# A change to a kernel

A Trainium2 kernel in Tile. Each change is traced through the code before it is run; then its result is given, and at the end why.

## The inputs

From the reference program:

~~~python
D_MODEL = 2048
BATCH = 1
SEQ = 512
DEPTH = 1
DEC_BATCH = 8
DEC_SEQ = 1
PAST_LEN = 4096
PAGE_SIZE = 128
HEAD_DIM = 128
A_Q_HEADS = 8
A_KV_HEADS = 2
A_GQA = A_Q_HEADS // A_KV_HEADS
A_WINDOW = 128
B_GROUPS = ((128, 1), (512, 4), (2048, 16))
B_HEADS_PER_GROUP = 4
N_B_GROUPS = len(B_GROUPS)
B_HEADS = N_B_GROUPS * B_HEADS_PER_GROUP
BAND_BLOCK = 128
A_Q_W = A_Q_HEADS * HEAD_DIM
A_KV_W = A_KV_HEADS * HEAD_DIM
B_W = B_HEADS * HEAD_DIM
B_OUT_W = B_HEADS_PER_GROUP * HEAD_DIM
IN_SPLITS = (A_Q_W, A_KV_W, A_KV_W, B_W, B_W, B_W, D_MODEL, D_MODEL)
N_IN = sum(IN_SPLITS)
N_ALIBI_HEADS = A_Q_HEADS + B_HEADS
ATTN_SCALE = HEAD_DIM ** -0.5
PEER_HEADS = 8
PEER_NKEYS = 128
PEER_EXPERTS = PEER_NKEYS * PEER_NKEYS
PEER_DKEY = 128
PEER_TOPK = 16
PEER_CHUNK = 128
NORM_EPS = 1e-6
NEG_INF = -1e30
kernel_name = 'hybrid_swa_sink_dilated_peer_step'
_drawn_inputs = setup_inputs
def setup_inputs(seed: int = 0) -> dict:
    key = jax.random.key(seed)
    ks = jax.random.split(key, 24)
    def nrm(k, shape, scale):
        return jax.random.normal(k, shape, jnp.float32) * scale
    def gain(k, shape):
        return 1.0 + 0.02 * jax.random.normal(k, shape, jnp.float32)
    la = min(A_WINDOW, PAST_LEN)
    l1, l2, l3 = (min(w, PAST_LEN) for w, _ in B_GROUPS)
    return {
        'x_prompt': nrm(ks[0], (BATCH, SEQ, D_MODEL), 1.0),
        'x_sample': nrm(ks[1], (DEC_BATCH, DEC_SEQ, D_MODEL), 1.0),
        'cache_a_kv': nrm(ks[2], (DEPTH, DEC_BATCH, la, 2, A_KV_HEADS, HEAD_DIM), 1.0),
        'cache_b1_kv': nrm(ks[3], (DEPTH, DEC_BATCH, l1, 2, B_HEADS_PER_GROUP, HEAD_DIM), 1.0),
        'cache_b2_kv': nrm(ks[4], (DEPTH, DEC_BATCH, l2, 2, B_HEADS_PER_GROUP, HEAD_DIM), 1.0),
        'cache_b3_kv': nrm(ks[5], (DEPTH, DEC_BATCH, l3, 2, B_HEADS_PER_GROUP, HEAD_DIM), 1.0),
        'norm1_w': gain(ks[6], (DEPTH, D_MODEL)),
        'w_in': nrm(ks[7], (DEPTH, D_MODEL, N_IN), D_MODEL ** -0.5),
        'q_norm_a': gain(ks[8], (DEPTH, HEAD_DIM)),
        'k_norm_a': gain(ks[9], (DEPTH, HEAD_DIM)),
        'sink_a': nrm(ks[10], (DEPTH, A_Q_HEADS), 0.5),
        'q_norm_b': gain(ks[11], (DEPTH, HEAD_DIM)),
        'k_norm_b': gain(ks[12], (DEPTH, HEAD_DIM)),
        'w_branch_a': nrm(ks[13], (DEPTH, A_Q_W, D_MODEL), A_Q_W ** -0.5),
        'w_branch_b': nrm(ks[14], (DEPTH, B_OUT_W, D_MODEL), B_OUT_W ** -0.5),
        'w_out': nrm(ks[15], (DEPTH, D_MODEL, D_MODEL), D_MODEL ** -0.5),
        'norm2_w': gain(ks[16], (DEPTH, D_MODEL)),
        'peer_wq': nrm(ks[17], (DEPTH, D_MODEL, PEER_HEADS * PEER_DKEY), D_MODEL ** -0.5),
        'peer_subkeys': nrm(ks[18], (DEPTH, 2, PEER_NKEYS, PEER_DKEY // 2), (PEER_DKEY // 2) ** -0.5),
        'peer_u': nrm(ks[19], (DEPTH, PEER_EXPERTS, D_MODEL), D_MODEL ** -0.5),
        'peer_v': nrm(ks[20], (DEPTH, PEER_EXPERTS, D_MODEL), PEER_HEADS ** -0.5),
    }
def setup_inputs(seed=0):
    import zlib
    import numpy as np
    out = dict(_drawn_inputs(seed))
    spreads = {}
    factors = {'norm1_w': 2.776,
     'q_norm_a': 4.624,
     'k_norm_a': 3.571,
     'q_norm_b': 6.299,
     'k_norm_b': 4.288,
     'sink_a': 8.0,
     'norm2_w': 4.433}
    for name, (base, spread) in spreads.items():
        noise = np.random.default_rng([zlib.crc32(name.encode()), seed]).standard_normal(out[name].shape)
        drawn = base * np.exp(spread * noise) if base else spread * noise
        out[name] = __import__('jax').numpy.asarray(drawn.astype(out[name].dtype))
    for name, factor in factors.items():
        out[name] = (out[name] * factor).astype(out[name].dtype)
    return out
~~~

## The kernel

This version passes the check below. Parts that the changes do not touch are left out, as marked.

~~~python
from collections import deque
from contextlib import ExitStack
import numpy as np
import concourse.bass as bass
import concourse.bacc as bacc
import concourse.tile as tile
from concourse import mybir
from concourse.bass_utils import run_bass_kernel_spmd
import concourse._compat as _compat
def _warn_once_fixed(msg, *args, **kwargs):
    pass
_compat.warn_once_per_call_stack = _warn_once_fixed
_compat.log.warn_once_per_call_stack = _warn_once_fixed
F32 = mybir.dt.float32
F32R = mybir.dt.float32r
BF16 = mybir.dt.bfloat16
U32 = mybir.dt.uint32
I32 = mybir.dt.int32
AF = mybir.ActivationFunctionType
OP = mybir.AluOpType
AX = mybir.AxisListType
PSUM = bass.MemoryType.PSUM
DRAM = bass.MemoryType.DRAM
P = 128
SEQ, DB = 512, 8
T = SEQ + DB
TH = T // 2
D = 2048
KC = D // P
HD = 128
NA, NKV, NG, NJ = 8, 2, 3, 4
DIL = (1, 4, 16)
EPS = 1e-6
SCALE = HD ** -0.5
BIG = 1e32
SLOPES = [float(np.float32(2.0) ** np.float32(-8.0 * i / 20)) for i in range(1, 21)]
PH, NK, TOPK = 8, 128, 16
ND, NS = 392, 128
TT, NTT = 128, 5
TILES = [(ND, NS)] + [(i * (ND // 4), ND // 4) for i in range(4)]
GC, NGC = 28, 14
KA = 12
NEXP = 128
GRP = 4
INLINE = {g * GRP + i for g in range(NEXP // GRP) for i in ((0, 2) if g % 4 else (0,))}
SPILLED = [i for i in range(NEXP) if i not in INLINE]
NSPILL = len(SPILLED)
TICK = 16
NACT = 3
COPY_EVERY = 9
WB = 3
MANUAL = ('PE', 'SP')
HALF = 44
NCB = 6
NGB = 3
PACE = 3.1
LEAD = 4
C_ID, C_IO, C_N1, C_N2, C_QK, C_SK, C_SR, C_MK, C_END = 0, 128, 256, 272, 288, 292, 300, 301, 317
def _tables():
    q = np.arange(128)[:, None]
    j = np.arange(256)[None]
    d1 = (q - j + 128).astype(np.float32)
    t1 = np.where((d1 >= 0) & (d1 <= 128), d1, np.float32(BIG))
    d4 = q - np.arange(128)[None]
    t2 = np.where(d4 >= 0, 4 * d4, BIG)
    t3 = np.where((d4 >= 0) & (d4 % 4 == 0), 4 * d4, BIG)
    return np.concatenate([t1, t2, t3], 1).astype(np.float32)
def _sample_bias():
    out = np.zeros((64, 512), np.float32)
    step = (128 - np.arange(128)).astype(np.float32)
    for r in range(64):
        kv, g = r // 32, r % 4
        out[r, :128] = -np.float32(SLOPES[kv * 4 + g]) * step
    for r in range(32):
        for g in range(NG):
            out[r, 128 + g * 128:256 + g * 128] = -np.float32(SLOPES[8 + g * 4 + r // 8]) * (step * DIL[g])
    return out
def _layout(a):
    f = {k: np.asarray(v) for k, v in a.items()}
    o = {}
    x = np.concatenate([f["x_prompt"].reshape(SEQ, D), f["x_sample"].reshape(DB, D)], 0)
    o["xT"] = x.T.reshape(KC, P, T).transpose(1, 0, 2)
    o["win"] = f["w_in"][0].reshape(KC, P, 80, P).transpose(2, 1, 0, 3)
    o["wba"] = f["w_branch_a"][0].reshape(8, P, 8, 2, P).transpose(2, 1, 3, 0, 4)
    o["wbb"] = f["w_branch_b"][0].reshape(4, P, 4, 4, P).transpose(2, 1, 3, 0, 4)
    o["wout"] = f["w_out"][0].reshape(KC, P, KC, P).transpose(2, 1, 0, 3)
    o["wq"] = f["peer_wq"][0].reshape(KC, P, PH, P).transpose(2, 1, 0, 3)
    o["uT"] = f["peer_u"][0].reshape(NEXP, P, KC, P).transpose(0, 3, 2, 1)
    o["un"] = f["peer_u"][0]
    o["vn"] = f["peer_v"][0]
    o["v"] = f["peer_v"][0].reshape(NEXP // GRP, GRP, P, 4, 2, 256).transpose(0, 3, 2, 4, 1, 5)
    sk = np.zeros((P, 256), np.float32)
    for c in range(2):
        sk[c * 64:(c + 1) * 64, c * 128:(c + 1) * 128] = f["peer_subkeys"][0, c].T
    o["sk"] = sk
    caches = [f["cache_a_kv"][0], f["cache_b1_kv"][0], f["cache_b2_kv"][0], f["cache_b3_kv"][0]]
    ks, vs = [], []
    for c, dil in zip(caches, (1,) + DIL):
        sub = c[:, ::dil]
        k, v = sub[:, :, 0], sub[:, :, 1]
        if len(ks):
            k, v = v, k
        for l, x, axes in ((ks, k, (3, 2, 0, 1)), (vs, v, (1, 2, 0, 3))):
            l.append(x.transpose(axes).reshape(P, -1, 16, P).transpose(1, 0, 2, 3))
    o["kS"] = np.concatenate(ks[:1] + vs[1:], 0)
    o["vS"] = np.concatenate(vs[:1] + ks[1:], 0)
    for i, c in enumerate(caches):
        o[f"c{i}"] = c.reshape(DB, c.shape[1], -1)
    cst = np.zeros((P, C_END), np.float32)
    cst[:, C_ID:C_ID + 128] = np.eye(128, dtype=np.float32)
    cst[:, C_IO:C_IO + 128] = np.arange(128, dtype=np.float32)[None]
    cst[:, C_N1:C_N1 + 16] = f["norm1_w"][0].reshape(16, P).T
    cst[:, C_N2:C_N2 + 16] = f["norm2_w"][0].reshape(16, P).T
    for i, n in enumerate(("q_norm_a", "k_norm_a", "q_norm_b", "k_norm_b")):
        cst[:, C_QK + i] = f[n][0]
    cst[:, C_SK:C_SK + 8] = f["sink_a"][0][None]
    cst[:64, C_SR] = np.broadcast_to(f["sink_a"][0].reshape(2, 1, 4), (2, 8, 4)).reshape(64)
    cst[:64, C_MK:C_MK + 16] = np.arange(64)[:, None] // 4 == np.arange(16)
    o["cst"] = cst
# ... lines 120 to 122 left out
_OUTS = {
# ... lines 124 to 131 left out
    "s3": (DB, 2048, 2 * NJ * HD),
}
def _plan():
    p = [("win", 8 + i) for i in range(4)] + [("win", i) for i in range(8)]
    for j in range(NJ):
        for g in range(NG):
            p += [("win", b + g * 4 + j) for b in (12, 24, 36)]
    p += [("win", 48 + i) for i in range(32)]
    for c in range(0, KC, 2):
        p.append(("wba", c // 2))
        if c % 4 == 0:
            p.append(("wbb", c // 4))
    p += [("wout", i) for i in range(KC)] + [("wq", i) for i in range(PH)]
    p += [("uT", i) for i in SPILLED]
    for g in range(NEXP // GRP):
        p += [("uT", i) for i in range(g * GRP + (g > 0), min(NEXP, g * GRP + GRP + 1)) if i in INLINE]
        p += [("v", (g, q)) for q in range(4)]
    return p
def _program(tc, I, O):
    nc = tc.nc
    V, A, PE, G_, S_ = nc.vector, nc.scalar, nc.tensor, nc.gpsimd, nc.sync
    perm = ExitStack()
    perm.enter_context(tc.manual_schedule(engines={getattr(mybir.EngineType, e) for e in MANUAL}))
    cp = perm.enter_context(tc.tile_pool(name="cp", bufs=1))
    wp = perm.enter_context(tc.tile_pool(name="wp", bufs=2))
    tp = perm.enter_context(tc.tile_pool(name="tp", bufs=3))
    dp = perm.enter_context(tc.tile_pool(name="dp", bufs=1, space=DRAM))
    mmp = perm.enter_context(tc.tile_pool(name="mmp", bufs=2, space=PSUM))
    cst = cp.tile([P, C_END], F32, name="cst")
    A.dma_start(cst, I["cst"])
    ident = cst[:, C_ID:C_ID + 128]
    iota = cst[:, C_IO:C_IO + 128]
    ones = cp.tile([P, P], F32, name="ones")
    V.memset(ones, 1.0)
    onesR = cp.tile([P, P], F32R, name="onesR")
    V.tensor_copy(onesR, ones)
    epst = cp.tile([P, 1], F32, name="epst")
    V.memset(epst, EPS)
    wqk = cp.tile([P, 4], F32, name="wqk")
    rstd = cp.tile([P, 2, TH], F32, name="rstd")
    osm = cp.tile([P, 12, DB], F32, name="osm")
    eg = cp.tile([P, 2, P], F32, name="eg")
    def slot(tag, dt, chunks=KC):
        return cp.tile([P, chunks, T], dt, name=tag, tag=tag)
    def halves(dt):
        a, b = slot("S1a", dt, 8), slot("S1b", dt, 8)
        return lambda k: (a if k < 8 else b)[:, k % 8]
    def parts(dt):
        a, b = slot("S0", dt, KA), slot("S0g", dt, KC - KA)
        return lambda k: a[:, k] if k < KA else b[:, k - KA]
    def whole(t):
        return lambda k: t[:, k]
    def v2(ap):
        return ap.rearrange("p (h t) -> p h t", h=2)
    def tmp0():
        return tp.tile([P, T], F32, name="t0", bufs=2)
    def tmp1():
        return tp.tile([P, T], F32, name="t1", bufs=2)
    XH = parts(F32R)
    XL = halves(F32R)
    sg_d = dp.tile([2, KC, P, T], F32, name="sg_d")
    st_d = dp.tile([NJ, 2, 2, SEQ], F32, name="st_d")
    q_d = dp.tile([96, P], F32, name="q_d")
    p_d = dp.tile([96, P], F32, name="p_d")
    o_d = dp.tile([12, P, SEQ], F32, name="o_d")
    act_d = dp.tile([NSPILL, P, ND], F32, name="act_d")
    g_d = dp.tile([NGC, P, NK, GC], F32, name="g_d")
    clock = {"n": 0}
    first, active, queue = deque(), deque(), deque()
    def soon(f, lag=1):
        first.append((clock["n"] + lag, f))
    def step():
        while len(active) < NACT and queue:
            active.append(queue.popleft())
        if active:
            g = active.popleft()
            try:
                next(g)
                active.append(g)
            except StopIteration:
                step()
    def tick():
        clock["n"] += 1
        if clock["n"] % COPY_EVERY == 0:
            emit_copy()
        if first and first[0][0] <= clock["n"]:
            first.popleft()[1]()
        else:
            step()
    def drain(all_=True):
        while first:
            first.popleft()[1]()
        while all_ and (active or queue):
            step()
    copies = []
    for ci in (3, 2, 1, 0):
        L = I[f"c{ci}"].shape[1]
        for b in range(DB):
            for r in range(1, L, 256):
                copies.append((ci, b, r, min(L, r + 256)))
    def emit_copy():
        if copies:
            ci, b, r0, r1 = copies.pop()
            S_.dma_start(O[f"s{ci}"][b, r0 - 1:r1 - 1, :], I[f"c{ci}"][b, r0:r1, :])
    def load(src):
        raw = wp.tile([P, 2048], F32, name="wr", bufs=2)
        S_.dma_start(raw, src)
        return raw
    plan = _plan()
    ahead = {}
    def split(key, parts=False):
# ... lines 243 to 245 left out
        raw = wp.tile([P, 2048], F32, name="wr", bufs=2)
        S_.dma_start(raw[:, :1024] if parts else raw, src[:, :1024] if parts else src)
        out = []
        def rest():
            S_.dma_start(raw[:, 1024:], src[:, 1024:])
        def half():
            i = len(out)
            r = raw[:, i * 1024:(i + 1) * 1024]
            h = wp.tile([P, 1024], F32R, name="wh", bufs=WB)
            A.activation(h, r, AF.Copy)
            l = wp.tile([P, 1024], F32R, name="wl", bufs=WB)
            V.tensor_tensor(l, r, h, op=OP.subtract)
            out.append((h, l))
        half()
        return out, half, rest
    def stream(key):
        w, half, _ = ahead.pop(key) if key in ahead else split(key)
        if len(w) < 2:
            half()
        late.clear()
        i = pos["i"]
        assert plan[i] == key, (plan[i], key)
        pos["i"] += 1
        if i + 1 < len(plan) and i:
            nw = split(plan[i + 1])
            ahead[plan[i + 1]] = nw
            late.append((cnt["m"] + HALF, nw))
        return w
    late = []
    pos = {"i": 0}
    def psum_mm():
        return mmp.tile([P, 2, 512], F32, name="mm")
    cnt = {"m": 0, "t": 0}
    def pick(w, c):
        wt, c = divmod(c, 1024)
        return w[wt][0][:, c:c + P], w[wt][1][:, c:c + P]
    def terms(outs, items, begin=True, end=True):
        n = len(items)
        for i, (wh, wl, yh, yl) in enumerate(items):
            for a, (u, y) in enumerate(((wh, yh), (wh, yl), (wl, yh))):
                for ps, lo, hi in outs:
                    PE.matmul(ps, u, y[lo >= ND][:, lo % ND:hi - lo + lo % ND] if isinstance(y, tuple) else y[:, lo:hi],
                              start=(begin and i == 0 and a == 0), stop=(end and i == n - 1 and a == 2))
                    cnt["m"] += (hi - lo) / TH
                    if late and cnt["m"] >= late[0][0]:
                        w, half, _ = late.pop()[1]
                        if len(w) < 2:
                            half()
                    while cnt["m"] >= (cnt["t"] + 1) * TICK:
                        cnt["t"] += 1
                        tick()
    def cut(ps):
        return [(ps[:, h, :TH], h * TH, h * TH + TH) for h in range(2)]
    def dot3(ps, w, x, ks=range(KC), w0=0):
        terms(ps if isinstance(ps, list) else cut(ps),
              [pick(w, w0 + i * P) + (x[0](k), x[1](k)) for i, k in enumerate(ks)])
    at = ExitStack()
    pa = at.enter_context(tc.tile_pool(name="pa", bufs=4, space=PSUM))
    n1 = ExitStack()
    n1s = n1.enter_context(tc.tile_pool(name="n1", bufs=1))
    xr = [n1s.tile([P, 2, T], F32, name=f"xr{i}") for i in range(8)]
    xsq = n1s.tile([P, 2, T], F32, name="xsq")
    def rms(src, ps):
        for h in range(2):
            PE.matmul(ps[h], ones, src[:, h * TH:(h + 1) * TH], start=True, stop=True)
        for h in range(2):
            A.activation(rstd[:, h], ps[h], AF.Ln, bias=epst, scale=1.0 / D)
        A.activation(rstd, rstd, AF.Exp, scale=-0.5)
# ... lines 314 to 316 left out
        ps = psum_mm()
        pre[c] = cut(ps)
    fw = [split(plan[0], True)]
    def norm_part(i):
        for k in range(2):
            kk = i * 2 + k
            w1 = cst[:, C_N1 + kk:C_N1 + kk + 1]
            A.activation(XH(kk), xr[i][:, k], AF.Copy, scale=w1)
            V.scalar_tensor_tensor(XL(kk), xr[i][:, k], w1, XH(kk), op0=OP.mult, op1=OP.subtract)
        if i == 0:
            A.activation(xsq, xr[0], AF.Square)
        else:
            s = n1s.tile([P, 2, T], F32, name="sq", bufs=2)
            A.activation(s, xr[i], AF.Square)
            G_.tensor_tensor(xsq, xsq, s, op=OP.add)
    def first_part(t, k):
        terms(pre[8 + t], [pick(fw[t][0], k * P) + (XH(k), XL(k))], k == 0, k == KC - 1)
# ... lines 334 to 362 left out
    rps = [pa.tile([P, 512], F32, name="a")[:, :TH] for _ in range(2)]
    pre[10] = [(pa.tile([P, 512], F32, name="a")[:, :TH], h * TH, h * TH + TH) for h in range(2)]
    def start_attention():
# ... lines 366 to 368 left out
        qk = at.enter_context(tc.tile_pool(name="qk", bufs=4))
        sp = at.enter_context(tc.tile_pool(name="sp", bufs=1))
        tab = sp.tile([P, 512], F32, name="tab")
        S_.dma_start(tab, I["tab"])
        sbias = sp.tile([64, 512], F32, name="sbias")
        S_.dma_start(sbias, I["sbias"])
        qs = sp.tile([P, 160], F32, name="qs")
        kn = sp.tile([P, 112], F32, name="kn")
        vn = sp.tile([P, 112], F32, name="vn")
    def proj(c):
        z = tmp0()
        if c in pre:
            for h, (ps, _, _) in enumerate(pre.pop(c)):
                V.tensor_tensor(v2(z)[:, h], ps, rstd[:, h], op=OP.mult)
        else:
            w = stream(("win", c))
            ps = psum_mm()
            dot3(ps, w, xw)
            V.tensor_tensor(v2(z), ps[:, :, :TH], rstd, op=OP.mult)
        return z
    def normed(c, wcol, name, bufs, then):
# ... lines 390 to 392 left out
        sH = sp.tile([P, T], F32R, name="sH", bufs=2)
        sL = sp.tile([P, T], F32R, name="sL", bufs=2)
        A.activation(sH, sq, AF.Copy)
        G_.tensor_tensor(sL, sq, sH, op=OP.subtract)
        def rest():
            rs = sp.tile([P, 2, TH], F32, name="rs", bufs=2)
            for h in range(2):
                m = pa.tile([P, 512], F32, name="a")
                PE.matmul(m[:, :TH], onesR, sH[:, h * TH:(h + 1) * TH], start=True, stop=False)
                PE.matmul(m[:, :TH], onesR, sL[:, h * TH:(h + 1) * TH], start=False, stop=True)
                A.activation(rs[:, h], m[:, :TH], AF.Ln, bias=epst, scale=1.0 / HD)
            A.activation(rs, rs, AF.Exp, scale=-0.5)
            n = qk.tile([P, T], F32, name=name, bufs=bufs)
            V.scalar_tensor_tensor(v2(n), v2(z), wcol, rs, op0=OP.mult, op1=OP.mult)
            then(n)
        soon(rest, 3)
    def q_head(c, wi, qcols, then):
        def got(n):
            V.tensor_copy(qcols, n[:, SEQ:])
            then(n)
        normed(c, wqk[:, wi:wi + 1], "q", 9, got)
    def k_head(c, wi, kcols, out, h, then):
        def got(n):
            V.tensor_copy(kcols, n[:, SEQ:])
            W = out.shape[-1]
            G_.dma_start(out[0, h], n[:, SEQ - W:SEQ])
            then(n)
        normed(c, cst[:, C_QK + wi:C_QK + wi + 1], "k", 5, got)
    def v_head(c, vcols, out, h, then, classes=False):
        z = proj(c)
        V.tensor_copy(vcols, z[:, SEQ:])
        W = out.shape[-1]
        G_.dma_start(out[1, h], z[:, SEQ - W:SEQ])
        def rest():
            pt = pa.tile([P, 512], F32, name="a")
            for b in range(4):
                PE.transpose(pt[:, b * P:(b + 1) * P], by4(z, b) if classes else z[:, b * P:(b + 1) * P], ident)
            r = qk.tile([P, 4, HD], F32, name="vr", bufs=5)
            A.activation(r, pt.rearrange("p (b d) -> p b d", b=4), AF.Copy)
            then(r)
        soon(rest, 2)
    def by4(x, r):
        return x[:, :SEQ].rearrange("p (i r) -> p r i", r=4)[:, r]
    def scores(S, off, q, k, b, k0, nk, table, slope):
        ps = pa.tile([P, 512], F32, name="a")
        PE.matmul(ps[:, :nk], q[:, b * P:(b + 1) * P], k[:, k0:k0 + nk], start=True, stop=True)
        V.scalar_tensor_tensor(S[:, off:off + nk], table, -slope, ps[:, :nk], op0=OP.mult, op1=OP.add)
    def flip(S, i, n):
        m = min(4, n - i)
        pt = pa.tile([P, 512], F32, name="a")
        for t in range(m):
            PE.transpose(pt[:, t * P:(t + 1) * P], S[:, (i + t) * P:(i + t + 1) * P], ident)
        A.activation(S[:, i * P:(i + m) * P], pt[:, :m * P], AF.Copy)
    def pv(h, b, S, vblocks):
        op = pa.tile([P, 512], F32, name="a")
        for i, v in enumerate(vblocks):
            PE.matmul(op[:, :P], v, S[:, i * P:(i + 1) * P], start=(i == 0), stop=(i == len(vblocks) - 1))
        o = sp.tile([P, P], F32, name="oe", bufs=4)
        V.tensor_copy(o, op[:, :P])
        G_.dma_start(o_d[h, :, b * P:(b + 1) * P], o)
    def attn_a(h, b, c):
# ... lines 454 to 457 left out
        S = sp.tile([P, 256], F32, name="SA", bufs=NACT)
# ... lines 459 to 461 left out
        st = sp.tile([P, 4], F32, name="st", bufs=4)
# ... lines 463 to 478 left out
    def attn_b(j, q, k, vr):
# ... lines 480 to 482 left out
        S0 = sp.tile([P, 4, 256], F32, name="S0b", bufs=2)
        S1 = sp.tile([P, 4, 256], F32, name="S1b", bufs=2)
# ... lines 485 to 489 left out
        for r in (0, 2):
            ps = pa.tile([P, 512], F32, name="a")
# ... lines 492 to 500 left out
        st = [sp.tile([P, 2, 4], F32, name=f"st{x}", bufs=2) for x in range(2)]
        so = [sp.tile([P, 2, 4], F32, name=f"so{x}", bufs=2) for x in range(2)]
# ... lines 503 to 517 left out
        for x, S in enumerate((S0, S1)):
            f = sp.tile([P, 3, 4], F32, name=f"sf{x}", bufs=2)
# ... lines 520 to 542 left out
        op = pa.tile([P, 512], F32, name="a")
# ... lines 544 to 551 left out
        o = sp.tile([P, SEQ], F32, name="ob", bufs=2)
# ... lines 553 to 557 left out
    def setter(c, key, n=1):
        def f(t):
            c[key] = t
        return f
# ... lines 562 to 573 left out
        def ready(n, h=h, kv=kv):
            c = {"q": n, "k": ca[kv]["k"], "v": ca[kv]["v"]}
            for b in range(4):
                queue.append(attn_a(h, b, c))
        q_head(h, 0, qsa[:, kv, :, g], ready)
    OK = [O["kb0"], O["kb1"], O["kb2"]]
# ... lines 580 to 584 left out
            def put(lst, g):
                def f(t):
                    lst[g] = t
                return f
            def last(t, g=g, j=j, qq=qq, kk=kk, vv=vv):
                vv[g] = t
                if g == NG - 1:
                    queue.append(attn_b(j, qq, kk, vv))
# ... lines 593 to 595 left out
    def new_rows():
        pr = pa.tile([P, 512], F32, name="a")
        PE.transpose(pr[:112, 0:128], kn, ident)
        PE.transpose(pr[:112, 128:256], vn, ident)
        nr = sp.tile([112, 256], F32, name="nr")
# ... lines 601 to 609 left out
    def sample():
        sT = sp.tile([P, 160], F32, name="sT")
        pq = pa.tile([P, 512], F32, name="a")
        PE.transpose(pq[:96, :P], qs[:, 64:], ident)
        qr = sp.tile([96, P], F32, name="qr")
        V.tensor_copy(qr, pq[:96, :P])
        G_.dma_start(q_d, qr)
        def fetch(src, i):
            x = qk.tile([P, T], F32, name="q", bufs=9)[:, :512]
            A.dma_start(x, I[src][i // 4][:, (i % 4) * 4:(i % 4) * 4 + 4].rearrange("p a b -> p (a b)"))
            return x
        def group_a(src, cols, dst):
            xs = [fetch(src, i) for i in range(4)]
            for _ in range(4):
                yield
            for i, x in enumerate(xs):
                ps = pa.tile([P, 512], F32, name="a")
                PE.matmul(ps[:64], cols, x, start=True, stop=True)
                for c in range(4):
                    m = cst[:64, C_MK + i * 4 + c:C_MK + i * 4 + c + 1]
                    V.scalar_tensor_tensor(dst, ps[:64, c * P:(c + 1) * P], m, dst, op0=OP.mult, op1=OP.add)
                yield
        def group_b(src, rows, dst):
            got = deque()
            for c in range(24 + 3):
                if c < 24:
                    x = fetch(src, 4 + c)
                    r = qk.tile([P, T], F32, name="k", bufs=5)[:, :512]
                    A.dma_start(r, rows[c * 4:c * 4 + 4].rearrange("(o a) b -> o (a b)", o=1).to_broadcast([P, 512]))
                    got.append((x, r))
                if c >= 3:
                    x, r = got.popleft()
# ... lines 642 to 648 left out
        la = sp.tile([64, 129], F32, name="la")
# ... lines 650 to 652 left out
        prod = sp.tile([P, 160], F32, name="prod")
# ... lines 654 to 657 left out
        pl = pa.tile([P, 512], F32, name="a")
        PE.matmul(pl[:64, 128:129], prod[:, :64], ones[:, 0:1], start=True, stop=True)
        V.tensor_copy(la[:, 128:129], pl[:64, 128:129])
        pl2 = pa.tile([P, 512], F32, name="a")
        for g in range(NG):
            PE.transpose(pl2[:32, g * P:(g + 1) * P], sT[:, 64 + g * 32:96 + g * 32], ident)
            PE.matmul(pl2[:32, 384 + g:385 + g], prod[:, 64 + g * 32:96 + g * 32], ones[:, 0:1], start=True, stop=True)
        lb = sp.tile([32, NG, 129], F32, name="lb")
        V.tensor_tensor(lb[:, :, :128], pl2[:32, :384].rearrange("p (g m) -> p g m", g=NG),
# ... lines 667 to 669 left out
        sa = sp.tile([64, 4], F32, name="sa")
        V.tensor_reduce(sa[:, 0:1], la, axis=AX.X, op=OP.max)
        V.tensor_scalar(sa[:, 0:1], sa[:, 0:1], sr, -1.0, op0=OP.max, op1=OP.mult)
        A.activation(la, la, AF.Exp, bias=sa[:, 0:1], accum_out=sa[:, 1:2])
# ... lines 674 to 677 left out
        sb = sp.tile([32, 4], F32, name="sb")
        lbf = lb.rearrange("p g m -> p (g m)")
        V.tensor_reduce(sb[:, 0:1], lbf, axis=AX.X, op=OP.max, negate=True)
        A.activation(lbf, lbf, AF.Exp, bias=sb[:, 0:1], accum_out=sb[:, 1:2])
        V.reciprocal(sb[:, 3:4], sb[:, 1:2])
        V.tensor_scalar(lbf, lbf, sb[:, 3:4], None, op0=OP.mult)
        da = sp.tile([64, 64], F32, name="da")
        V.tensor_scalar(da, ident[:64, :64], la[:, 128:129], None, op0=OP.mult)
        db = sp.tile([32, NG, 32], F32, name="db")
        for g in range(NG):
            V.tensor_scalar(db[:, g], ident[:32, :32], lb[:, g, 128:129], None, op0=OP.mult)
        yield
        yield
        yield
        G_.dma_start(p_d.rearrange("(g r) m -> r g m", g=NG), lb[:, :, :P])
        pp = pa.tile([P, 512], F32, name="a")
        PE.transpose(pp[:, 0:64], la[:, :128], ident[:64, :64])
        PE.matmul(pp[:, 64:128], ones[:64, :], da, start=True, stop=True)
        for g in range(NG):
            PE.matmul(pp[:, 128 + g * 32:160 + g * 32], ones[:32, :], db[:, g], start=True, stop=True)
        pT = sp.tile([P, 64], F32, name="pT")
        A.activation(pT, pp[:, :64], AF.Copy)
        vc = sp.tile([P, 160], F32, name="vc")
        V.tensor_tensor(vc[:, :64].rearrange("p (c g) -> p c g", g=4),
# ... lines 702 to 705 left out
        va = sp.tile([64, P], F32, name="va")
# ... lines 707 to 709 left out
        pt = pa.tile([P, 512], F32, name="a")
        PE.transpose(pt[:, :64], va, ident[:64, :64])
        V.tensor_tensor(vc[:, :64], vc[:, :64], pt[:, :64], op=OP.add)
        V.tensor_tensor(vc[:, 64:], vc[:, 64:], prod[:, 64:], op=OP.add)
# ... lines 714 to 723 left out
    def load_o():
        for h in range(12):
            o = bt.tile([P, T], F32, name="ol", bufs=2)
            G_.dma_start(o[:, :SEQ], o_d[h])
            V.tensor_copy(o[:, SEQ:], osm[:, h, :])
            d, k = (oa, h) if h < 8 else (ob, h - 8)
            A.activation(d[0](k), o, AF.Copy)
            V.tensor_tensor(d[1](k), o, d[0](k), op=OP.subtract)
            yield
    def gate(n, c):
        z = proj(48 + n * KC + c)
        A.activation(z, z, AF.Exp, scale=-1.0)
        V.tensor_scalar(z, z, 1.0, None, op0=OP.add)
        s = tmp1()
        V.reciprocal(s, z)
        G_.dma_start(sg_d[n, c], s)
    br = ExitStack()
    for n in range(2):
        for c in range(KC):
            gate(n, c)
            if (n, c) == (0, 0):
                drain(False)
            if "sample" not in sl and not active and not queue:
                sl["sample"] = True
                queue.append(sample())
            if "sample" in sl and "OA" not in sl and not active and not queue and not first:
                at.close()
                slp = perm.enter_context(tc.tile_pool(name="sl", bufs=1))
                sl["OA"] = slp.tile([P, KC, T], F32R, name="S2", tag="S2")
                sl["OB"] = slp.tile([P, 8, T], F32R, name="S3", tag="S3")
                bt = br.enter_context(tc.tile_pool(name="bt", bufs=1))
                queue.append(load_o())
    assert "OA" in sl
    drain()
    mH = parts(F32R)
    mL = halves(F32R)
    for c in range(KC):
        if c % 2 == 0:
            wa = stream(("wba", c // 2))
        if c % 4 == 0:
            wb = stream(("wbb", c // 4))
        t = []
        for n, (w, o, nk, w0) in enumerate(((wa, oa, 8, (c % 2) * 1024), (wb, ob, 4, (c % 4) * 512))):
            g = bt.tile([P, T], F32, name=f"g{n}", bufs=2)
            G_.dma_start(g, sg_d[n, c])
            ps = psum_mm()
            dot3(ps, w, o, range(nk), w0)
            V.tensor_tensor(v2(g), v2(g), ps[:, :, :TH], op=OP.mult)
            t.append(g)
        V.tensor_tensor(t[0], t[0], t[1], op=OP.add)
        A.activation(mH(c), t[0], AF.Copy)
        V.tensor_tensor(mL(c), t[0], mH(c), op=OP.subtract)
    acc = slp.tile([P, KC, T], F32, name="acc", tag="S2")
    HHt = slp.tile([P, KC, ND], F32R, name="HH", tag="S3")
    HGt = slp.tile([P, KC, NS], F32R, name="HG", tag="S3g")
    ssq = bt.tile([P, T], F32, name="ssq")
    for c in range(KC):
        w = stream(("wout", c))
        if c < 4:
            S_.dma_start(acc[:, c * 4:c * 4 + 4, :], I["xT"][:, c * 4:c * 4 + 4, :])
        ps = psum_mm()
        dot3(ps, w, (mH, mL))
        V.tensor_tensor(v2(acc[:, c]), v2(acc[:, c]), ps[:, :, :TH], op=OP.add)
        w2 = cst[:, C_N2 + c:C_N2 + c + 1]
        A.activation(HHt[:, c], acc[:, c, :ND], AF.Copy, scale=w2)
        A.activation(HGt[:, c], acc[:, c, ND:], AF.Copy, scale=w2)
        if c == 0:
            A.activation(ssq, acc[:, c], AF.Square)
        else:
            s = tmp0()
            A.activation(s, acc[:, c], AF.Square)
            V.tensor_tensor(ssq, ssq, s, op=OP.add)
    HLt = cp.tile([P, KC, ND], F32R, name="HL", tag="S0")
    HLGt = cp.tile([P, KC, NS], F32R, name="HLG", tag="S0g")
    hw = (whole(HHt), whole(HLt))
    hg = (whole(HGt), whole(HLGt))
    for c in range(KC):
        w2 = cst[:, C_N2 + c:C_N2 + c + 1]
        V.scalar_tensor_tensor(HLt[:, c], acc[:, c, :ND], w2, HHt[:, c], op0=OP.mult, op1=OP.subtract)
        V.scalar_tensor_tensor(HLGt[:, c], acc[:, c, ND:], w2, HGt[:, c], op0=OP.mult, op1=OP.subtract)
    def q_product(h):
        w = stream(("wq", h))
        ps = psum_mm()
        terms([(ps[:, 0, :ND], 0, ND), (ps[:, 1, :NS], ND, T)],
              [pick(w, k * P) + tuple((d(k), g(k)) for d, g in zip(hw, hg)) for k in range(KC)])
        return ps
    psq = q_product(0)
    psr = psum_mm()
    rms(ssq, [psr[:, h, :TH] for h in range(2)])
    br.close()
    pr = ExitStack()
    rt = ExitStack()
    ix = rt.enter_context(tc.tile_pool(name="ix", bufs=1))
    tk = ExitStack()
    i1T = ix.tile([P, ND], BF16, name="i1T")
    i2T = ix.tile([P, ND], BF16, name="i2T")
    gH = ix.tile([P, ND], F32R, name="gH")
    gL = ix.tile([P, ND], F32R, name="gL")
    rstd_ = rstd.rearrange("p h t -> p (h t)")
    def u_tile(i):
        w = stream(("uT", i))
        ps = psum_mm()[:, 0, :ND]
        dot3([(ps, 0, ND)], w, hw)
        act = tp.tile([P, ND], F32, name="t1", bufs=2)
        V.tensor_tensor(act, ps, rstd_[:, :ND], op=OP.mult)
        A.activation(act, act, AF.Gelu)
        return act
    nu = 0
    cell = {}
    def spill_u():
        nonlocal nu
        act = u_tile(SPILLED[nu])
        G_.dma_start(act_d[nu], act)
        nu += 1
    sc_p = tk.enter_context(tc.tile_pool(name="scp", bufs=4, space=PSUM))
    k1 = tk.enter_context(tc.tile_pool(name="k1", bufs=1))
    sk = k1.tile([P, 256], F32, name="sk")
    S_.dma_start(sk, I["sk"])
    HN = NTT * PH * 2 * TOPK
    s1b = cp.tile([TT, 4096], F32, name="s1b", tag="S1b")
    hs = s1b[:, :HN].rearrange("p (t h c k) -> p t h c k", t=NTT, h=PH, c=2)
    hi = s1b[:, HN:2 * HN].bitcast(U32).rearrange("p (t h c k) -> p t h c k", t=NTT, h=PH, c=2)
    s1b0 = 2 * HN
    hf = s1b[:, s1b0:s1b0 + 256].rearrange("p (h c k) -> p h c k", h=PH, c=2)
    ab = s1b[:, s1b0 + 256:s1b0 + 512].bitcast(U32).rearrange("p (c x) -> p c x", c=2)
    abf = s1b[:, s1b0 + 768:s1b0 + 1024].rearrange("p (c x) -> p c x", c=2)
    pos_ = s1b[:, s1b0 + 512:s1b0 + 640]
    res = s1b[:, s1b0 + 1024:s1b0 + 1408].rearrange("p (c h k) -> p c h k", c=3, h=PH)
    qT = cp.tile([P, PH, T], F32, name="qT", tag="S1a")
    NC1 = 4 * TOPK
    NC_ = NC1 + 12 * 4
    def top16(vals, idx, src, n):
        w = k1.tile([TT, 128], F32, name="wk", bufs=2)[:src.shape[0]]
        V.max(vals[:, 0:8], src)
        V.max_index(idx[:, 0:8], vals[:, 0:8], src)
        V.match_replace(w[:, :n], vals[:, 0:8], src, -3e38)
        V.max(vals[:, 8:16], w[:, :n])
        V.max_index(idx[:, 8:16], vals[:, 8:16], w[:, :n])
    def halves_top(h):
        yield
        def score(t):
            t0, m = TILES[t]
            ps = sc_p.tile([P, 512], F32, name="sc")
            PE.matmul(ps[:m, :256], qT[:, h, t0:t0 + m], sk, start=True, stop=True)
            return ps
        nxt = score(0)
        yield
        for t in range(NTT):
            ps = nxt
            if t + 1 < NTT:
                nxt = score(t + 1)
            for c in range(2):
                m = TILES[t][1]
                top16(hs[:m, t, h, c], hi[:m, t, h, c], ps[:m, c * 128:c * 128 + 128], 128)
                yield
        cell["halves"] = cell.get("halves", 0) + 1
        if cell["halves"] == PH:
            queue.append(best_all())
    def best_all():
        s1a = cp.tile([TT, 4096], F32, name="s1a", tag="S1a")
        bs = k1.tile([TT, PH, TOPK], F32, name="bs")
        bc = k1.tile([TT, PH * TOPK], U32, name="bc")
        sm = k1.tile([TT, PH], F32, name="sm")
        i16 = iota[:, :TOPK].unsqueeze(1).unsqueeze(1).to_broadcast([P, PH, TOPK, TOPK])
        eq = s1a[:, 2048:].rearrange("p (h s a) -> p h s a", h=PH, s=TOPK)
        def cand(t):
            m = TILES[t][1]
            c = s1a[:m, (t % 2) * 1024:(t % 2) * 1024 + PH * NC_].rearrange("p (h n) -> p h n", h=PH)
            G_.tensor_tensor(c[:, :, :NC1].rearrange("p h (a b) -> p h a b", a=4),
                             hs[:m, t, :, 0, 0:4].unsqueeze(3).to_broadcast([m, PH, 4, TOPK]),
                             hs[:m, t, :, 1, :].unsqueeze(2).to_broadcast([m, PH, 4, TOPK]), op=OP.add)
            G_.tensor_tensor(c[:, :, NC1:].rearrange("p h (a b) -> p h a b", a=12),
                             hs[:m, t, :, 0, 4:].unsqueeze(3).to_broadcast([m, PH, 12, 4]),
                             hs[:m, t, :, 1, 0:4].unsqueeze(2).to_broadcast([m, PH, 12, 4]), op=OP.add)
            return c
        nxt = cand(0)
        yield
        yield
        for t in range(NTT):
            cur = nxt
            t0, m = TILES[t]
            for h in range(PH):
                top16(bs[:m, h], bc[:m, h * TOPK:(h + 1) * TOPK], cur[:, h], NC_)
                yield
# ... lines 908 to 910 left out
            g = res_[:, 2]
            V.tensor_tensor(g, bs_, bs_[:, :, 0:1].to_broadcast([m, PH, TOPK]), op=OP.subtract)
            A.activation(g, g, AF.Exp)
            V.tensor_copy(hf_, hi[:m, t])
# ... lines 915 to 924 left out
            V.reciprocal(sm_, sm_)
            V.tensor_tensor(g, g, sm_.unsqueeze(2).to_broadcast([m, PH, TOPK]), op=OP.mult)
            yield
            for c in range(2):
                x = abf_[:, c].rearrange("p (h s) -> p h s", h=PH)
                V.tensor_tensor(eq_, x.unsqueeze(3).to_broadcast([m, PH, TOPK, TOPK]), i16[:m], op=OP.is_equal)
                yield
                G_.tensor_tensor(eq_, eq_, hf_[:, :, c, :].unsqueeze(2).to_broadcast([m, PH, TOPK, TOPK]), op=OP.mult)
                yield
                yield
                V.tensor_reduce(res_[:, c], eq_, axis=AX.X, op=OP.add)
                yield
            rows = res_.rearrange("p c h s -> p c (h s)")
            if t == 0:
                V.scalar_tensor_tensor(eg[:, 0], rows[:, 0], float(NK), rows[:, 1], op0=OP.mult, op1=OP.add)
                V.tensor_copy(eg[:, 1], rows[:, 2])
                yield
                continue
            ps = sc_p.tile([P, 512], F32, name="sc")
            for x in range(3):
                PE.transpose(ps[:, x * P:x * P + m], rows[:, x], ident[:m, :m])
            ts = slice(t0, t0 + m)
            V.tensor_copy(i1T[:, ts], ps[:, 0:m])
            V.tensor_copy(i2T[:, ts], ps[:, P:P + m])
            A.activation(gH[:, ts], ps[:, 2 * P:2 * P + m], AF.Copy)
            V.tensor_tensor(gL[:, ts], ps[:, 2 * P:2 * P + m], gH[:, ts], op=OP.subtract)
            yield
        queue.append(build_g())
    def build_g():
        tk.close()
        gp = rt.enter_context(tc.tile_pool(name="gp", bufs=1))
        gps = rt.enter_context(tc.tile_pool(name="gps", bufs=2, space=PSUM))
# ... lines 957 to 959 left out
        def products(t0, Bt, AA):
            ps = gps.tile([P, 4, P], F32, name="gq")
            for t in range(4):
                for x in range(2):
                    PE.matmul(ps[:, t], Bt[:, t], AA[:, t, x], start=x == 0, stop=x == 1)
            ch, tl = divmod(t0, GC)
            if tl == 0:
                st["g"] = cp.tile([P, NK, GC], F32, name="stg", tag="S1a" if ch % 2 else "S1b")
            stg = st["g"]
            dst = stg[:, :, tl:tl + 4].rearrange("p i t -> p t i")
            A.activation(dst, ps, AF.Copy)
            if tl + 4 == GC:
                G_.dma_start(g_d[ch], stg)
        for n in range(ND // 4):
            t0 = n * 4
            def bc4(a, i=0, m=4):
                return a[:, t0 + i:t0 + i + m].unsqueeze(2).to_broadcast([P, m, P])
            eA = gp.tile([P, 4, P], BF16, name="eA")
            V.tensor_tensor(eA, io4, bc4(i1T), op=OP.is_equal)
            Bt = gp.tile([P, 4, P], F32R, name="Bt", bufs=2)
            V.tensor_tensor(Bt, io4, bc4(i2T), op=OP.is_equal)
            AA = gp.tile([P, 4, 2, P], F32R, name="AA", bufs=2)
            G_.tensor_tensor(AA[:, 3, 0], eA[:, 3], bc4(gH.bitcast(F32), 3, 1)[:, 0], op=OP.mult)
            for t in range(3):
                A.activation(AA[:, t, 0], eA[:, t], AF.Copy, scale=gH.bitcast(F32)[:, t0 + t:t0 + t + 1])
            G_.tensor_tensor(AA[:, :, 1], eA, bc4(gL.bitcast(F32)), op=OP.mult)
            todo.append((t0, Bt, AA))
            if n:
                products(*todo.popleft())
            yield
            if n % 3 == 2:
                yield
        products(*todo.popleft())
    for h in range(PH):
        if h:
            psq = q_product(h)
        V.tensor_tensor(qT[:, h, :ND], psq[:, 0, :ND], rstd_[:, :ND], op=OP.mult)
        V.tensor_tensor(qT[:, h, ND:], psq[:, 1, :NS], rstd_[:, ND:], op=OP.mult)
        queue.append(halves_top(h))
    W2 = GRP * ND
    NGRP = NEXP // GRP
    Cs, Gs, cbuf, acts = {}, {}, [], []
    nv = 0
    cpl = vp = g2 = None
    def start_experts():
        nonlocal cpl, vp, g2
        cpl = perm.enter_context(tc.tile_pool(name="cpl", bufs=1))
        vp = perm.enter_context(tc.tile_pool(name="vp", bufs=1, space=PSUM))
        ga = cp.tile([P, 2 * GRP, ND], F32, name="ga", tag="S1a")
        g2 = ga.rearrange("p (x i) t -> p x (i t)", x=2)
        c8 = cp.tile([P, 10, ND], F32R, name="c8", tag="S1b")
        cbuf.extend((c8[:, 2 * i], c8[:, 2 * i + 1]) for i in range(5))
        for i in range(5, NCB):
            t_ = cpl.tile([P, 2, ND], F32R, name=f"cb{i}")
            cbuf.append((t_[:, 0], t_[:, 1]))
    def gathered():
        idx = cpl.tile([P, P], I32, name="idx")
        dots = cpl.tile([P, P], F32, name="dots")
        V.tensor_copy(idx, eg[:, 0])
        homes = ((cpl, "gb"), (slp, "S3g"), (cp, "S0g"))
        def buf(j):
            pool, tag = homes[j % NGB]
            return pool.tile([P, D], F32, name=f"gb{j % NGB}", tag=tag)
        def rows(src, use):
            fetched = deque()
            due = clock["n"]
            for j in range(P + NGB - 1):
                if j < P:
                    g = buf(j)
                    G_.indirect_dma_start(out=g, out_offset=None, in_=src,
                                          in_offset=bass.IndirectOffsetOnAxis(ap=idx[:, j:j + 1], axis=0))
                    fetched.append((j, g))
                if len(fetched) == NGB or j >= P:
                    use(*fetched.popleft())
                due += PACE
                while clock["n"] < due and not cell.get("rush"):
                    yield
        def turn(src, put):
            for q in range(2):
                ps = vp.tile([P, 2, 512], F32, name="gt")
                for c in range(KC // 2):
                    PE.transpose(ps[:, c // 4, (c % 4) * P:(c % 4) * P + P], src(q * 8 + c), ident)
                put(q, ps)
                yield
        hd = buf(0).rearrange("p (c t) -> p c t", c=KC)
        for q in range(2):
            cs = slice(q * 8, q * 8 + 8)
            V.tensor_tensor(hd[:, cs], HGt.bitcast(F32)[:, cs], HLGt.bitcast(F32)[:, cs], op=OP.add)
            V.tensor_tensor(hd[:, cs], hd[:, cs], rstd_[:, ND:].unsqueeze(1).to_broadcast([P, 8, NS]), op=OP.mult)
        for _ in range(4):
            yield
        hn = cpl.tile([P, D], F32, name="hb")
        yield from turn(lambda c: hd[:, c],
                        lambda q, ps: A.activation(hn[:, q * 1024:(q + 1) * 1024].rearrange("p (x n) -> p x n", x=2),
                                                   ps, AF.Copy))
        def dot(j, g):
            V.scalar_tensor_tensor(g, g, 1.0, hn, op0=OP.mult, op1=OP.mult, accum_out=dots[:, j:j + 1])
        yield from rows(I["un"], dot)
        coef = dots
        A.activation(coef, coef, AF.Gelu)
        V.tensor_tensor(coef, coef, eg[:, 1], op=OP.mult)
        sums = cpl.tile([P, D], F32, name="hb")
        def add(j, g):
            if j == 0:
                V.tensor_scalar(sums, g, coef[:, 0:1], None, op0=OP.mult)
            else:
                V.scalar_tensor_tensor(sums, g, coef[:, j:j + 1], sums, op0=OP.mult, op1=OP.add)
        yield from rows(I["vn"], add)
        yield
        yield
        def put(q, ps):
            dst = acc[:, q * 8:q * 8 + 8, ND:]
            V.tensor_tensor(dst, dst, ps.rearrange("p x (c n) -> p (x c) n", c=4), op=OP.add)
        yield from turn(lambda c: sums[:, c * P:(c + 1) * P], put)
    def load_g(g):
        if g >= NGRP:
            return
        gm = g2[:, g % 2].rearrange("p (c x) -> p c x", c=NGC)
        G_.dma_start(gm, g_d[:, :, g * GRP:(g + 1) * GRP, :].rearrange("c p i t -> p c (i t)"))
        Gs[g] = gm.rearrange("p c (i t) -> p c i t", i=GRP)
    def c_tile(i, act):
        a3 = act.rearrange("p (c t) -> p c t", c=NGC)
        V.tensor_tensor(a3, a3, Gs[i // GRP][:, :, i % GRP, :], op=OP.mult)
        ch, cl = cbuf[i % NCB]
        A.activation(ch, act, AF.Copy)
        V.tensor_tensor(cl, act, ch, op=OP.subtract)
        Cs[i] = (ch, cl)
    def c_of(i):
        if i >= NEXP or i in Cs:
            return
        if i % GRP == 0 and i // GRP not in Gs:
            load_g(i // GRP)
        if i in INLINE:
# ... lines 1093 to 1099 left out
    def load_act():
        acts.append(tp.tile([P, ND], F32, name="t0", bufs=2) if len(acts) % 4 < 2 else
                    cpl.tile([P, ND], F32, name="ta", bufs=2))
        G_.dma_start(acts[-1], act_d[len(acts) - 1])
    def v_group(g):
        nonlocal nv
        for dq in range(4):
            w = stream(("v", (g, dq)))
            for d2 in range(2):
                dc = dq * 4 + d2 * 2
                wh, wl = w[d2]
                nv += 1
                ps = vp.tile([P, 2, 512], F32, name="vv") if nv % 3 == 0 else psum_mm()
                for t in range(GRP):
                    for dl in range(2):
                        c = t * 256 + dl * P
                        terms([(ps[:, dl, :ND], 0, ND)], [(wh[:, c:c + P], wl[:, c:c + P]) + Cs[g * GRP + t]],
                              t == 0, t == GRP - 1)
                dst = acc[:, dc:dc + 2, :ND]
                V.tensor_tensor(dst, dst, ps[:, :, :ND], op=OP.add)
                if g == NGRP - 1:
                    (G_ if dc < KC - 2 else S_).dma_start(O["y"][dc:dc + 2].rearrange("c p t -> p c t"), acc[:, dc:dc + 2])
    routed = False
    while nu < NSPILL:
        spill_u()
        if not routed and not active and not queue:
            routed = True; print("ROUTED", nu, clock)
            rt.close()
            pr.close()
            start_experts()
            load_g(0)
    if not routed:
        drain()
        rt.close()
        pr.close()
        start_experts()
    perm.enter_context(tc.manual_schedule(engines={mybir.EngineType.PE, mybir.EngineType.SP, mybir.EngineType.Pool}))
    queue.append(gathered())
    c_of(0)
    for g in range(NGRP):
        for i in range(g * GRP + 1, g * GRP + GRP + 1):
            c_of(i)
        if g == NGRP - 1:
            cell["rush"] = True
            drain()
        v_group(g)
    while copies:
        emit_copy()
    print("END", clock, cnt); perm.close()
def _assemble(r):
    y = r["y"].reshape(D, T).T
    def kvt(a):
        return np.ascontiguousarray(a.transpose(3, 0, 1, 2))[None, None]
    def smp(a, H):
        return a.reshape(1, DB, a.shape[1], 2, H, HD)
    return (np.ascontiguousarray(y[:SEQ]).reshape(1, SEQ, D),
            np.ascontiguousarray(y[SEQ:]).reshape(DB, 1, D),
            kvt(r["ka"]), kvt(r["kb0"]), kvt(r["kb1"]), kvt(r["kb2"]),
            smp(r["s0"], NKV), smp(r["s1"], NJ), smp(r["s2"], NJ), smp(r["s3"], NJ))
def _build(arrays):
    nc = bacc.Bacc("TRN2", target_bir_lowering=False, num_devices=1)
    I = {k: nc.dram_tensor("in_" + k, v.shape, mybir.dt.from_np(v.dtype), kind="ExternalInput").ap()
         for k, v in arrays.items()}
    O = {k: nc.dram_tensor("out_" + k, s, F32, kind="ExternalOutput").ap() for k, s in _OUTS.items()}
    with tile.TileContext(nc, schedule_with_timeline_sim=True) as tc:
        _program(tc, I, O)
    return nc
def kernel(**inputs):
    arrays = _layout(inputs)
    nc = _build(arrays)
    r = run_bass_kernel_spmd(nc, [{"in_" + k: v for k, v in arrays.items()}], core_ids=[0])
    return _assemble({k: r.results[0]["out_" + k] for k in _OUTS})
~~~

## The check

Each version is built for the chip and then run in the instruction-level simulator with its race detector on. The run must end, and the outputs must be finite and agree with the reference within bounds. A version can fail by a data race, a semaphore race, a deadlock, NaN or inf, wrong values, a read of memory that it has not written, or a refusal by the build. The simulator fills memory that was never written with NaN and refuses most reads of bytes that still belong to an earlier tile. Tile gives a tile its slot at its first write; tiles of one tag take their slots in the order in which the code first writes them, while other ready work may be reordered; a deadlock over slots is found when the kernel is built.

## Change 1, to the kernel above

~~~diff
--- before.py
+++ after.py
@@ -84,7 +84,7 @@
     o["wba"] = f["w_branch_a"][0].reshape(8, P, 8, 2, P).transpose(2, 1, 3, 0, 4)
     o["wbb"] = f["w_branch_b"][0].reshape(4, P, 4, 4, P).transpose(2, 1, 3, 0, 4)
     o["wout"] = f["w_out"][0].reshape(KC, P, KC, P).transpose(2, 1, 0, 3)
-    o["wq"] = f["peer_wq"][0].reshape(KC, P, PH, P).transpose(2, 1, 0, 3)
+    o["wq"] = f["peer_wq"][0].reshape(2, KC // 2, P, PH // 2, 2 * P).transpose(3, 0, 2, 1, 4)
     o["uT"] = f["peer_u"][0].reshape(NEXP, P, KC, P).transpose(0, 3, 2, 1)
     o["un"] = f["peer_u"][0]
     o["vn"] = f["peer_v"][0]
@@ -141,7 +141,7 @@
         p.append(("wba", c // 2))
         if c % 4 == 0:
             p.append(("wbb", c // 4))
-    p += [("wout", i) for i in range(KC)] + [("wq", i) for i in range(PH)]
+    p += [("wout", i) for i in range(KC)] + [("wq", (i, h)) for i in range(PH // 2) for h in range(2)]
     p += [("uT", i) for i in SPILLED]
     for g in range(NEXP // GRP):
         p += [("uT", i) for i in range(g * GRP + (g > 0), min(NEXP, g * GRP + GRP + 1)) if i in INLINE]
@@ -801,13 +801,25 @@
         w2 = cst[:, C_N2 + c:C_N2 + c + 1]
         V.scalar_tensor_tensor(HLt[:, c], acc[:, c, :ND], w2, HHt[:, c], op0=OP.mult, op1=OP.subtract)
         V.scalar_tensor_tensor(HLGt[:, c], acc[:, c, ND:], w2, HGt[:, c], op0=OP.mult, op1=OP.subtract)
-    def q_product(h):
-        w = stream(("wq", h))
+    def q_pair(hp):
         ps = psum_mm()
-        terms([(ps[:, 0, :ND], 0, ND), (ps[:, 1, :NS], ND, T)],
-              [pick(w, k * P) + tuple((d(k), g(k)) for d, g in zip(hw, hg)) for k in range(KC)])
+        pg = pgs[hp % 2]
+        for half in range(2):
+            w = stream(("wq", (hp, half)))
+            for kl in range(KC // 2):
+                k, be = half * (KC // 2) + kl, (half + kl == 0, half * kl == KC // 2 - 1)
+                wt, c = divmod(kl * 256, 1024)
+                wh, wl = (x[:, c:c + 256] for x in w[wt])
+                for hl in range(2):
+                    terms([(ps[:, hl, :ND], 0, ND)], [pick(w, kl * 256 + hl * P) + (HHt[:, k], HLt[:, k])], *be)
+                for x, (u, y) in enumerate(((HGt[:, k], wh), (HLGt[:, k], wh), (HGt[:, k], wl))):
+                    PE.matmul(pg, u, y, start=be[0] and x == 0, stop=be[1] and x == 2)
+                    cnt["m"] += 256 / TH
         return ps
-    psq = q_product(0)
+    qg = ExitStack()
+    qgp = qg.enter_context(tc.tile_pool(name="qgp", bufs=1, space=PSUM))
+    pgs = [qgp.tile([P, 512], F32, name=f"pg{x}")[:, :256] for x in range(2)]
+    psq = q_pair(0)
     psr = psum_mm()
     rms(ssq, [psr[:, h, :TH] for h in range(2)])
     br.close()
@@ -835,7 +847,8 @@
         act = u_tile(SPILLED[nu])
         G_.dma_start(act_d[nu], act)
         nu += 1
-    sc_p = tk.enter_context(tc.tile_pool(name="scp", bufs=4, space=PSUM))
+    tk.enter_context(qg)
+    sc_p = tk.enter_context(tc.tile_pool(name="scp", bufs=2, space=PSUM))
     k1 = tk.enter_context(tc.tile_pool(name="k1", bufs=1))
     sk = k1.tile([P, 256], F32, name="sk")
     S_.dma_start(sk, I["sk"])
@@ -990,12 +1003,24 @@
             if n % 3 == 2:
                 yield
         products(*todo.popleft())
-    for h in range(PH):
-        if h:
-            psq = q_product(h)
-        V.tensor_tensor(qT[:, h, :ND], psq[:, 0, :ND], rstd_[:, :ND], op=OP.mult)
-        V.tensor_tensor(qT[:, h, ND:], psq[:, 1, :NS], rstd_[:, ND:], op=OP.mult)
-        queue.append(halves_top(h))
+    def q_rows(hp):
+        rows = k1.tile([P, 256], F32, name="qr", bufs=2)
+        A.activation(rows, pgs[hp % 2], AF.Copy)
+        yield
+        yield
+        ps = sc_p.tile([P, 512], F32, name="sc")
+        for hl in range(2):
+            PE.transpose(ps[:, hl * P:hl * P + P], rows[:, hl * P:hl * P + P], ident)
+        for hl in range(2):
+            V.tensor_tensor(qT[:, hp * 2 + hl, ND:], ps[:, hl * P:hl * P + P], rstd_[:, ND:], op=OP.mult)
+        yield
+        queue.extend(halves_top(hp * 2 + hl) for hl in range(2))
+    for hp in range(PH // 2):
+        if hp:
+            psq = q_pair(hp)
+        for hl in range(2):
+            V.tensor_tensor(qT[:, hp * 2 + hl, :ND], psq[:, hl, :ND], rstd_[:, :ND], op=OP.mult)
+        queue.append(q_rows(hp))
     W2 = GRP * ND
     NGRP = NEXP // GRP
     Cs, Gs, cbuf, acts = {}, {}, [], []
~~~

### Trace

1. The diff, hunk by hunk.
   - `_layout`: `wq` becomes (4, 2, 128, 8, 256), indexed pair, half, partition, kl, column.
   - `_plan`: eight `wq` keys, now `(i, h)`.
   - `q_product` becomes `q_pair`. `ps` is a two-bank `mm` tile, one bank per head. Two one-bank tiles `pg0`/`pg1` hold the 128 late tokens with the tokens on partitions.
   - `tk.enter_context(qg)`; pool `scp` goes from `bufs=4` to `bufs=2`.
   - `q_rows`: new tag `qr` in `k1`; an extra `sc` tile per pair; writes `qT[:, h, ND:]`; then queues two `halves_top`.

2. Weights. `reshape(2, 8, P, 4, 256)` splits row = half·1024 + kl·128 + p and column = hp·256 + c. After the transpose, one key gives [128, 8, 256], or 2048 floats, which fits `wr`. The source expression in `split` is left out; tuple keys already exist for `v`. Column kl·256 + hl·128 gives `divmod` (0,0) first, (0,896) for kl=3, hl=1, and (1,896) last. `wh` takes c up to 768 plus 256, within 1024. Layout and slices agree.

3. Flags. At half=0, kl=0, `be` is (True, False). At half=1, kl=3 it is (False, False), and at half=1, kl=7 it is (False, True). For half=0 the product is 0, never 7. The groups for hl=0, hl=1 and `pg` are open together: can one start flag clear another's bits? The Trainium skill says a first matmul clears one 2 KiB bank in the quadrants written. `ps[:, hl]` is 512 fp32, a bank each, and each `pg` is a [P,512] tile, so the groups are in separate banks. Closed.

4. `pg` operands. The stationary `HGt[:, k]` is [128,128] and the moving `wh` is [128,256], both F32R in SBUF; the output is [128,256] in PSUM. The three terms HG·wh, HLG·wh, HG·wl are the old product transposed. ScalarE may read PSUM, and `rows` is fp32 in SBUF. The transpose puts head dimension on partitions, as `qT` expects.

5. PSUM total: `mm` 2×2, `qgp` 2, `scp` 2, so 8 banks. `tk.close()` leaves `qgp` before `gps` opens. The SBUF growth is 2 KiB in `k1`, which gives way to a larger `gp`. Closed.

6. Can `pg0` be rewritten before `q_rows(0)` has copied it? One pair adds 16·(6·392+3·256)/260 = 192 to `cnt["m"]`, or 12 ticks. `q_rows(0)` copies on the first tick of pair 1, and pair 2 rewrites later. `q_rows(1)` is third in the rotation and copies about tick 3 of pair 2, before pair 3. Pairs 2 and 3 are never overwritten. The tile tracking orders these accesses. Closed.

7. The late weight half: at 12 per kl, `HALF` = 44 is reached in kl=3 after its sixth `terms` matmul, with three `pg` matmuls still to read `w[0]`. The new `wh` must wait for them; they do not depend on it. Closed.

8. Now `scp` with two slots. Each `halves_top` scores tile t+1 before it reads tile t:
   `nxt = score(t + 1)`
   then two `top16` calls, a yield after each. Up to `NACT` = 3 such generators run, holding more tiles than slots. Tile n+2 of tag `sc` needs the last reads of tile n or of tile n+1, which the code may write later. Is that merely a stall, or a cycle?

9. Two generators at first, g0 and g1, first tiles A0 and B0. A1 waits for A0's two reads, B1 for B0's. The `top16` order is A0c0, B0c0, A0c1, B0c1, all satisfied by tiles already scored. That is only a stall. Pair 2 includes a `q_rows` in the rotation: its `sc` tile waits for A3's two reads, and those need no later tile. No cycle there.

10. Now `top16` itself: `w = k1.tile(..., name="wk", bufs=2)`, first written by `match_replace`, which also reads the score tile. Tiles of tag `wk` are first written in code order. So a later `top16` cannot finish before an earlier one has obtained its scores.

11. Follow the rotation on into the spill loop. Heads 4 and 5 run; when head 3 ends, head 6 joins them. Call the score tiles E, F, G for heads 4, 5, 6. Each head's first call only yields, its second scores tile 0, and its third reads tile 0. Consecutive ticks:
    - head 4: score E2 (its slot waits for E1); top16 E1c0.
    - head 6: first call, only yields.
    - head 5: score F2; top16 F1c0.
    - head 4: E1c1.
    - head 6: score G0.
    - head 5: F1c1.
    - head 4: score E3; top16 E2c0.
    - head 6: score G1; top16 G0c0.
    - head 5: score F3; top16 F2c0.
    - head 4: top16 E2c1.

    The `sc` sequence is E2, F2, G0, E3, G1. With two slots, G0 takes E2's slot.

12. Close the loop. G0's matmul waits for E2's release, so for E2c1's `match_replace`. That instruction writes the `wk` tile two after G0c0's (G0c0, F2c0, E2c1), so it needs G0c0's `wk` written. G0c0 needs G0's scores. The cycle is G0 → E2c1 → G0c0 → G0. The matmul cannot be skipped.

13. Does the phase matter? A mid-run tile is last read 9 ticks after its scoring; a newcomer's first tile is read 3 ticks after. With two others mid-run, each scoring every 6 ticks, the tile two before was scored at most 5 ticks earlier, so its last read falls after the newcomer's first read. A shift of one tick leaves this so. With the former four slots, G0 would need a tile four back, E1: scored 10 ticks before G0, last read one tick before G0 is scored. That explains the old constant.

14. Values, banks, flags and the `pg` reuse hold. The one fault is the slot cycle between `sc` (two slots, three generators) and `wk` (two slots in code order). It does not depend on data or engine timing, and slot deadlocks are found when the kernel is built. The forecast is a deadlock. The remaining doubt is whether the real tick phase at head 6 matches this count.

Verdict before the run: it deadlocks (chance of passing: 8 in 100).

### Result

The version deadlocked.

~~~text
DeadlockException: Deadlock detected!
Tile wr_16690 (needed by I-16691, InstDMACopy from kernel.py::247) is waiting for a slot of tag 'wr' (without tag= or offset=, a tile's tag is its name) of pool 'wp' (bufs=2); all of that tag's slots are held by wr_16499, wr_16592.
Tile sc_16492 (needed by I-16493, InstMatmult from kernel.py::880) is waiting for a slot of tag 'sc' (without tag= or offset=, a tile's tag is its name) of pool 'scp' (bufs=2); all of that tag's slots are held by sc_16422, sc_16452.
Tile wh_16550 (needed by I-16551, InstActivation from kernel.py::255) is waiting for a slot of tag 'wh' (without tag= or offset=, a tile's tag is its name) of pool 'wp' (bufs=3); all of that tag's slots are held by wh_16413, wh_16465, wh_16501.
Tile wl_16503 (needed by I-16504, InstTensorTensor from kernel.py::257) is waiting for a slot of tag 'wl' (without tag= or offset=, a tile's tag is its name) of pool 'wp' (bufs=3); all of that tag's slots are held by wl_16375, wl_16415, wl_16467.
If the tiles on a line above must be live at the same time, raise bufs= for their tag or give some of them another tag.
  line 1194, in kernel: nc = _build(arrays)
  line 1189, in _build: with tile.TileContext(nc, schedule_with_timeline_sim=True) as tc:
~~~

## Trying a fix

Step 12 found this cycle: `sc_16492` at line 880 finds both `scp` slots held by `sc_16422` and `sc_16452`, likely its G0, E2 and F2. The waits of `wr_16690`, `wh_16550` and `wl_16503` follow from the stopped PE. Scores can leave PSUM before `top16`; banks are full.

~~~diff
--- before.py
+++ after.py
@@ -879,5 +879,7 @@
             ps = sc_p.tile([P, 512], F32, name="sc")
             PE.matmul(ps[:m, :256], qT[:, h, t0:t0 + m], sk, start=True, stop=True)
-            return ps
+            sv = k1.tile([P, 256], F32, name="sv", bufs=4)
+            A.activation(sv[:m], ps[:m, :256], AF.Copy)
+            return sv
         nxt = score(0)
         yield
~~~

Each `sc` slot is now freed by a copy written beside its matmul. The long-lived tiles are `sv`; in step 13's phases only the tile two back is read after a newcomer, so four slots suffice. They add 4 KiB to `k1`, about 9 KiB in all against at least 13 KiB for the later `gp`. Left-out allocations and a fault behind the deadlock remain the risk; the fp32 copy should keep the scores. Chance of passing: 85 in 100.

The patched version passed the check.

The passing run confirms the `sc` cycle; the patched version was not run on a chip. The patch cures it, keeps the change, and gives up 4 KiB and a ScalarE copy per score. "Each `sc` slot" is too wide: `q_rows` and `best_all` read theirs directly. "only the tile two back" is false: in step 11 F2, one back, is also read after G0c0. The space total rested partly on left-out lines.

## Why change 1 failed

The deciding rule is the check's: tiles of one tag are first written in the order in which the code writes them, here `wk`. The message names `sc` but not `wk`; the `wk` half of the cycle rests on the printed code and this rule. Before the change, `scp` had `bufs=4`: in step 11's rotation G0 would take E1's slot, and E1's last read stands before G0's scoring in the code.

On a chip. The build stops while the instructions are being ordered, so no program exists and nothing reaches a chip.

The trace in hindsight. The forecast was right, by the real cause. Steps 10 to 12 decided it. Two counts in step 13 are off for E1: it is scored 9 ticks before G0, not 10, and is last read 8 ticks after its own scoring, not 9. When head 3 ends, `step()` calls the next generator in the same tick, so that round is one tick shorter. E1's last read still comes one tick before G0 is scored, so the conclusion about four slots stands.

Recounted and holding: 192 per pair and 12 ticks; `HALF` reached after the sixth `terms` matmul of kl=3; eight banks.

Step 11 assumed the tick phase when the third head joins, and step 14 left that open. The result settles that a cycle on `sc` occurs, but names no head. The `sc` ids, 30 and 40 apart, likely fit that rotation, with an empty first call between the first two. Step 2 left the source expression in `split` unseen. The patched version keeps the layout, the flags, the separate `pg` banks and `bufs=2` for `scp`, and it passed, so the check found no second fault behind the deadlock.

To carry over. When a change lowers the `bufs` of a tag that interleaved generators score ahead into, run the rotation through the call where a new generator joins. Check whether freeing the oldest tile needs a second ordered tag, such as `wk`, that the newcomer must write first.
